# A change to a kernel

A Trainium2 kernel in raw Bass. Each change is traced through the code before it is run; then its result is given, and at the end why.

## The inputs

From the reference program:

~~~python
D_MODEL = 1024
BATCH = 1
SEQ = 256
DEPTH = 1
D_MIX = D_MODEL
D_CONF = D_MIX // 4
D_ATT = D_MIX // 4
D_SC = D_MIX // 4
D_POOL = D_MIX - D_CONF - D_ATT - D_SC
HEAD_DIM = 64
N_ATT_HEADS = D_ATT // HEAD_DIM
CONF_KERNEL = 31
SC_KERNEL = 3
POOL_WINDOWS = (2, 4, 8, 16)
N_POOL_GROUPS = len(POOL_WINDOWS)
POOL_GROUP_DIM = D_POOL // N_POOL_GROUPS
D_FF = 4 * D_MODEL
D_PLE = 256
Q_BLOCK = 128
EPS = 1e-6
SPLITS = (2 * D_CONF, D_ATT, D_ATT, D_ATT, N_ATT_HEADS, D_SC, D_SC, D_SC, D_POOL)
D_IN = sum(SPLITS)
SPLIT_IDX = tuple(int(s) for s in np.cumsum(SPLITS)[:-1])
DEPTH_2 = 2
N_EVEN = (DEPTH_2 + 1) // 2
N_ODD = DEPTH_2 // 2
ROPE_THETA = 10000.0
MLA_HEADS = 8
MLA_Q_LORA = 384
MLA_KV_LORA = 256
MLA_NOPE = 64
MLA_ROPE = 32
MLA_V = 64
DIFF_HEADS = 4
DIFF_HD = 64
DIFF_V = 2 * DIFF_HD
A_IN = MLA_Q_LORA + MLA_KV_LORA + MLA_ROPE + 2 * DIFF_HEADS * 2 * DIFF_HD + DIFF_HEADS * DIFF_V
A_MIX = MLA_HEADS * MLA_V + DIFF_HEADS * DIFF_V
SSM_HEADS = 8
def setup_inputs(seed=0):
    out = dict(first_inputs(seed))
    for name, value in second_inputs(seed + 1).items():
        if name != "x":
            out[name + "_2"] = value
    return out
def setup_inputs(seed=0):
    import zlib
    import numpy as np
    out = dict(_drawn_inputs(seed))
    spreads = {}
    factors = {'b_forget': 8.0,
     'conf_ln_g': 2.872,
     'conf_ln_b': 7.677,
     'pool_scale': 2.773,
     'g_ple_pre': 5.235,
     'a_q_norm_2': 8.0,
     'a_kv_norm_2': 8.0,
     'a_lq1_2': 5.757,
     'a_lk1_2': 200.0,
     'a_subln_2': 9.11,
     's_conv_b_2': 6.762,
     's_d_2': 200.0,
     's_norm_2': 39.65,
     'h_g_norm_2': 72.714,
     'h_lower_bound_2': 8.0,
     'norm_ffn_2': 5.936,
     'a_lq2_2': 5.433,
     'a_lk2_2': 4.901,
     's_dt_bias_2': 8.0,
     's_a_log_2': 8.0}
    for name, (base, spread) in spreads.items():
        noise = np.random.default_rng([zlib.crc32(name.encode()), seed]).standard_normal(out[name].shape)
        drawn = base * np.exp(spread * noise) if base else spread * noise
        out[name] = jnp.asarray(drawn.astype(out[name].dtype))
    for name, factor in factors.items():
        out[name] = (out[name] * factor).astype(out[name].dtype)
    return out
~~~

## The kernel

This version passes the check below. Parts that the changes do not touch are left out, as marked.

~~~python
from contextlib import ExitStack
import numpy as np
import concourse.bass as bass
from concourse import mybir
ALU = mybir.AluOpType
ACT = mybir.ActivationFunctionType
F32 = mybir.dt.float32
F32R = mybir.dt.float32r
BF16 = mybir.dt.bfloat16
I32 = mybir.dt.int32
AX = mybir.AxisListType.X
EPS = 1e-6
LAMBDA0 = 0.8 - 0.6 * float(np.exp(-0.3 * 0))
NEG = -1e30
NRAW = 3
# ... lines 16 to 18 left out
TAPS = 31
# ... lines 20 to 58 left out
        self.semaphore, self.value, self.now, self.filled = semaphore, {}, {}, False
    def up(self, name, *step):
        s, by = STEPS_OF.get(name, name), 16 if name.startswith("dma") else 1
        n = self.now.get(s, 0) + by
        self.now[s] = n
        assert self.value.setdefault((name, step), n) == n, (name, step)
        return self.semaphore(s), by
    def at(self, name, *step):
        return self.semaphore(STEPS_OF.get(name, name)), self.value[name, step] if self.filled else 1
# ... lines 68 to 75 left out
HALF = (slice(0, 512), slice(512, 1024))
def tokens(tb):
    return slice(128 * tb, 128 * tb + 128)
def program(nc, D, out):
    with ExitStack() as ctx:
# ... lines 81 to 88 left out
        up, at = tally.up, tally.at
# ... lines 90 to 101 left out
        raw = [sb(f"raw{i}", [128, 2048]) for i in range(NRAW)]
# ... lines 103 to 177 left out
        on = hsf[:, 1152:1664].rearrange("p (a b) -> p a b", a=2)
# ... lines 179 to 206 left out
        slots = []
        def slot(src, kt, n):
            slots.append((src, kt, n))
            return len(slots) - 1
# ... lines 211 to 217 left out
        SEG = {"a": 0, "b": 256, "q": 512, "k": 768, "v": 1024, "h": 1284, "sb": 1540, "c": 1796, "p": 2052}
        S = {}
        for n in ("a", "b", "q", "k", "v", "p", "h", "c", "sb"):
            S[n] = cols(w_in, SEG[n], 256)
        S["out"] = {i: krows(D["w_out"], 2 * i, 2) for i in (3, 2, 1, 0)}
        def mlp_slots(n, ups, down):
            got = [[] for _ in range(n)]
            for j in range(n + 3):
                if j < n:
                    got[j] += [cols(w, 256 * j, 256) for w in ups]
                if j >= 3:
                    got[j - 3] += [krows(down, 2 * (j - 3), 2)]
            return [y[:-1] for y in got], [y[-1] for y in got]
        UP, DOWN = {}, {}
        UP["ff"], DOWN["ff"] = mlp_slots(16, [D["w_up"]], D["w_down"])
        S["proj"] = krows(D["w_ple_proj"], 0, 2)
        S["gate"] = [krows(D["w_ple_gate"], 2 * i, 2) for i in range(4)]
        aw = D["a_w_in_2"]
        for n, c in (("dq", 672), ("dk", 1184)):
            S[n] = [kcols(aw, 4 * i, 4, c, 512) for i in range(2)]
        S["lat"] = [kcols(aw, 2 * i, 2, 0, 672) for i in range(4)]
        S["dv"] = [kcols(aw, 4 * i, 4, 1696, 512) for i in range(2)]
        S["uq"] = [cols(D["a_w_uq_2"], 384 * i, 384) for i in range(2)]
        S["ukv"] = krows(D["a_w_ukv_2"], 0, 2)
        S["aout"] = {i: krows(D["a_w_out_2"], 2 * i, 2) for i in (2, 3, 0, 1)}
        UP["f0"], DOWN["f0"] = mlp_slots(11, [D["ffn_gate_0"], D["ffn_up_0"]], D["ffn_down_0"])
        sw = D["s_w_in_2"]
        S["z"] = [kcols(sw, 4 * i, 4, 0, 512) for i in range(2)]
        S["hi"] = [kcols(sw, 4 * i, 4, 2568, 512) for i in range(2)]
        S["hf"] = [cols(sw, 2056 + 256 * i, 256) for i in range(2)]
        S["xbc"] = [cols(sw, 512 + 256 * i, 256) for i in range(4)]
        S["hq"] = [cols(sw, 1544 + 256 * i, 256) for i in range(2)]
# ... lines 250 to 257 stand in the diff
            return wh[i % NW][:, 0:slots[i][1] * slots[i][2]]
        def low_of(i):
            return wl[i % NW][:, 0:slots[i][1] * slots[i][2]]
        GAIN = [P(n, 0, 8) for n in ("g_mix_pre", "g_mlp_pre", "g_ple_pre", "nm0", "nf0", "nm1", "nf1")]
        ROW = {1: rows[:, 0, :], 2: rows[:, 1, :], 3: rows[:, 0, :]}
        ROW_READY = {1: ("dma_row0", 0), 2: ("dma_row1", 0), 3: ("dma_row0", 1)}
        ACC = {1: ((6, 0), (7, 2)), 2: ((6, 0), (3, 1)), 3: ((7, 2), (3, 1)), 4: ((4, 2), (7, 3)), 5: ((7, 1), (0, 2)),
               6: ((5, 2), (7, 1)), 7: ((7, 6), (0, 2))}
        TURN = {0: ((0, 1), (2, 3)), 1: ((4, 5), (6, 0)), 2: ((7, 2), (4, 5)), 3: ((6, 0), (6, 0)), 4: ((1, 0), (4, 2)),
                5: ((6, 5), (6, 5)), 6: ((6, 0), (5, 2))}
        LAST = {1: S["out"][0], 2: DOWN["ff"][15], 3: S["gate"][3], 4: S["aout"][1], 5: DOWN["f0"][10], 6: S["sout"][3],
                7: DOWN["f1"][10]}
        def sums_ready(n, tb, half):
            return at("pe_slot", LAST[n]) if (tb, half) == (1, 1) else at("pe_sums", n, tb, half)
        HEADS = {"ff": 4, "f0": 2, "f1": 2}
        HEAD = {"ff": ((3, 1), (4, 5)), "f0": ((6, 5), (1, 0)), "f1": ((3, 4), (6, 0))}
        RING = {"ff": ((7, 2), (4, 5)), "f0": ((3, 4), (6, 5)), "f1": ((1, 5), (3, 4))}
        NORM = {"ff": 1, "f0": 4, "f1": 6}
        def steps(i):
            if i >= 8:
                return ("logits", "exp", "scale", "turn", "mix")
            return ("logits", "exp", "scale") + (("sub", "turn", "mix", "norm", "back") if i % 2 else ())
        def tick(t, do):
            for i in range(15, -1, -1):
                if 0 <= t - i < len(steps(i)) and steps(i)[t - i] in do:
                    do[steps(i)[t - i]](i)
        LOGIT_BANK = (6, 2, 0, 4, 1, 2, 3, 5, 3, 7, 6, 3, 7, 5, 0, 1)
        TURN_BANK = {1: 0, 3: 2, 5: 4, 7: 2, 8: 4, 9: 1, 10: 3, 11: 4, 12: 6, 13: 0, 14: 5, 15: 0}
        MIX_BANK = {1: 1, 3: 2, 5: 5, 7: 6, 8: 0, 9: 1, 10: 2, 11: 5, 12: 6, 13: 1, 14: 6, 15: 5}
        BACK_BANK = {1: (1, 0), 3: (1, 0), 5: (4, 2), 7: (7, 3)}
        LEVEL_BANK = {0: (7, 7), 1: (2, 5), 2: (6, 0), 3: (2, 5), 4: (6, 0), 5: (3, 4), 6: (6, 0), 7: (3, 4), 8: (6, 0)}
        SEG_BANK = (3, 4, 3, 4, 3, 4, 3, 4)
        XBC_BANK = (2, 5, 6, 0)
        def tensor(e):
# ... lines 292 to 299 left out
            def weight(i):
                return [y.rearrange("p (k n) -> p k n", k=slots[i][1]) for y in (high_of(i), low_of(i))]
            def feat(i, o):
                wH, wL = weight(i)
                kt, nt = slots[i][1], slots[i][2] // 128
                e.wait_ge(*at("act_high", i))
                for t in range(nt):
                    c, y = slice(128 * t, 128 * t + 128), o[:, 256 * t:256 * t + 256]
                    for x in (xh, xl):
                        for k in range(kt):
                            mm(y, wH[:, k, c], x[:, k, :], x is xh and k == 0, False)
                    if t == 0:
                        e.wait_ge(*halves_ready(i))
                    for k in range(kt):
                        d = mm(y, wL[:, k, c], xh[:, k, :], False, k == kt - 1)
                d.then_inc(*up("pe_slot", i))
            def feat_parts(i, banks):
                wH, wL = weight(i)
                kt = slots[i][1]
                e.wait_ge(*at("act_high", i))
                for t in range(2):
                    c = slice(128 * t, 128 * t + 128)
                    for k in range(kt):
                        mm(ps[banks[t]][:, :], wH[:, k, c], xhl[:, k, :, :], k == 0, False)
                    if t == 0:
                        e.wait_ge(*halves_ready(i))
                    for k in range(kt):
                        d = mm(ps[banks[t]][:, 0:256], wL[:, k, c], xh[:, k, :], False, k == kt - 1)
                d.then_inc(*up("pe_slot", i))
            def tok(i, outs, tb, k0=0, first=True, final=True, x=(xh, xl), x_low=None):
                wH, wL = weight(i)
                kt, s = slots[i][1], tokens(tb)
                if tb == 0:
                    e.wait_ge(*at("act_high", i))
                for o, c in outs:
                    for k in range(kt):
# ... lines 336 to 338 left out
                for o, c in outs:
                    for k in range(kt):
                        mm(o, x[1][:, k0 + k, s], wH[:, k, c], False, False)
                if tb == 0:
                    e.wait_ge(*halves_ready(i))
                for o, c in outs:
                    for k in range(kt):
                        d = mm(o, x[0][:, k0 + k, s], wL[:, k, c], False, final and k == kt - 1)
# ... lines 347 to 360 left out
            def project_half(n, sl, i, tb, half, x_low=None):
                s, c, o = tokens(tb), HALF[half], ps[ACC[n][tb][half]][:, :]
                wH, wL = weight(sl[i])
                if (tb, half) == (0, 0):
                    e.wait_ge(*at("act_high", sl[i]))
# ... lines 366 to 371 left out
                if (tb, half) == (0, 0):
                    e.wait_ge(*halves_ready(sl[i]))
# ... lines 374 to 376 left out
            def project_end(n, sl, tb, half, order):
                s, c, o = tokens(tb), HALF[half], ps[ACC[n][tb][half]][:, :]
                for i in order[2:]:
                    wH, wL = weight(sl[i])
                    if (tb, half) == (0, 0):
                        e.wait_ge(*at("act_high", sl[i]))
# ... lines 383 to 385 left out
                    if (tb, half) == (0, 0):
                        e.wait_ge(*halves_ready(sl[i]))
# ... lines 388 to 405 left out
            def first_mixer():
# ... lines 407 to 411 left out
                for n, (w, x) in enumerate(((wH, xh), (wH, xl), (wL, xh))):
                    for t in range(2):
                        if n == 0:
                            e.wait_ge(*(at("act_high", 0) if t else at("act_first_high")))
                        elif n == 2:
                            e.wait_ge(*(halves_ready(S["a"]) if t else at("dve_first_low")))
# ... lines 418 to 533 left out
            def ffn(l):
# ... lines 535 to 550 left out
                def down_end(tb, half):
                    for j in range(n - 3, n):
                        wH, wL = weight(down[j])
                        if (tb, half) == (0, 0):
                            e.wait_ge(*halves_ready(down[j]))
# ... lines 556 to 640 left out
            def gate():
# ... lines 642 to 648 left out
                for i in order[:3]:
                    project(3, S["gate"], i, 0, order, at("dve_xl", 2, 0, 1) if i == order[0] else None)
                e.wait_ge(*at("act_embed", 0, 1))
                norm_turn(2, 1)
                for half in range(2):
                    project_half(3, S["gate"], 3, 0, half)
                e.wait_ge(*at("act_xh", 2, 1, 1))
                for i in order[:3]:
                    project(3, S["gate"], i, 1, order, at("dve_xl", 2, 1, 1) if i == order[0] else None)
                project_half(3, S["gate"], 3, 1, 0)
                e.wait_ge(*at("act_embed", 1, 1))
                norm_turn(3, 0)
                project_half(3, S["gate"], 3, 1, 1)
# ... lines 662 to 674 left out
            def attention():
                e.wait_ge(*at("act_gate", 1, 1))
                wide(3, ("dq", "dk"), {"dq": (3, 1), "dk": (7, 2)})
# ... lines 678 to 793 left out
                e.wait_ge(*halves_ready(S["ukv"]))
# ... lines 795 to 980 left out
                project(6, sl, 0, 1, order, at("dve_mix3_low", 0, 1))
                e.wait_ge(*at("dve_mix3_low", 1, 0))
                for half in range(2):
                    project_end(6, sl, 0, half, order)
                gated_turn(1)
                project(6, sl, 1, 1, order)
                e.wait_ge(*at("dve_mix3_low", 1, 1))
                project_end(6, sl, 1, 0, order)
                norm_turn(6, 0)
                project_end(6, sl, 1, 1, order)
            first_mixer()
            ffn("ff")
            gate()
            attention()
            ffn("f0")
            recurrent()
            ffn("f1")
        def scalar(e):
            squares = []
            def square(step, src, acc, scale):
                i, n = len(squares) % 2, src.shape[1]
                if len(squares) >= 2:
                    e.wait_ge(*at("act_square", *squares[-2]))
                squares.append(step)
                e.activation(junk[:, 512 * i:512 * i + n], src, ACT.Square, scale=scale, accum_out=acc).then_inc(
                    *up("act_square", *step))
            high = [0]
            def highs(upto):
                while high[0] <= min(upto, len(slots) - 1):
                    i = high[0]
                    e.wait_ge(*at(f"dma_raw{i % NRAW}", i))
# ... lines 1012 to 1017 stand in the diff
                    e.wait_ge(*at("dve_xf", n, tb, c))
                    e.activation(xh[:, 4 * c:4 * c + 4, tokens(tb)], xf[:, 4 * c:4 * c + 4, tokens(tb)], ACT.Copy).then_inc(
                        *up("act_xh", n, tb, c))
            def part_high(t0, t1, tb, step):
                e.activation(xh[:, t0:t1, tokens(tb)], xf[:, t0:t1, tokens(tb)], ACT.Copy).then_inc(*up("act_part_high", *step))
            def norm_squares(n, tb):
                for c in range(2):
                    if n == 0:
                        e.wait_ge(*at(f"dma_h{tb}"))
                    else:
                        e.wait_ge(*at("dve_h", n, tb, c))
                    square(("norm", n, tb, c), h[:, tb, HALF[c]], st[:, 3 * tb + c:3 * tb + c + 1], 1.0 / 32)
            def post_squares(n, tb):
                for c in range(2):
                    if n < 3:
                        e.wait_ge(*sums_ready(n, tb, c))
                        src = ps[ACC[n][tb][c]][:, :]
                    else:
                        e.wait_ge(*at("dve_embed", tb, c))
                        src = e0[:, tb, HALF[c]]
                    square(("post", n, tb, c), src, st[:, 6 + 3 * tb + c:7 + 3 * tb + c], 1.0 / 32)
            def softplus(who, x, a, u, w, l):
                e.wait_ge(*at("dve_softplus", who, "x"))
                e.activation(a, x, ACT.Abs).then_inc(*up("act_softplus", who, "abs"))
                e.wait_ge(*at("act_softplus", who, "abs"))
                e.activation(u, a, ACT.Exp, scale=-1.0).then_inc(*up("act_softplus", who, "exp"))
                e.wait_ge(*at("dve_softplus", who, "1+u"))
                e.wait_ge(*at("act_square", *squares[-1]))
                e.activation(l, w, ACT.Ln).then_inc(*up("act_softplus", who, "log"))
                e.wait_ge(*at("act_softplus", who, "log"))
                e.wait_ge(*at("dve_softplus", who, "kept"))
                e.activation(w, l, ACT.Exp, scale=-1.0).then_inc(*up("act_softplus", who, "inverse"))
            def tap(k):
# ... lines 1051 to 1054 left out
                e.activation(cacc[:, 1, :] if k == 0 else tap_ring[:, k % 6, :], upad[:, 1, k:k + 256], ACT.Identity,
                             scale=P("dw", TAPS + k)).then_inc(*up("act_tap", k))
            def first_mixer():
# ... lines 1058 to 1060 left out
                for c in range(2):
                    e.activation(hs[:, 1, HALF[c]], h[:, 1, HALF[c]], ACT.Identity, scale=st[:, 5:6]).then_inc(*up("act_hs", c))
# ... lines 1063 to 1065 left out
                for t in range(2):
                    x, y = (z.rearrange("p (k n) -> p k n", k=8)[:, :, 128 * t:128 * t + 128] for z in (raw_of(0), high_of(0)))
                    e.activation(y, x, ACT.Copy).then_inc(*(up("act_high", 0) if t else up("act_first_high")))
# ... lines 1069 to 1072 left out
                for i, (o, c) in enumerate(((idb, C_ID), (mab, C_MA), (mtb, C_MT))):
                    e.activation(o[:, :], C(c), ACT.Copy).then_inc(*up("act_masks", i))
# ... lines 1075 to 1084 left out
                for i in range(2):
                    r = slice(64 * i, 64 * i + 64)
                    e.activation(qm.rearrange("p (t i) n -> p t i n", i=2)[r, :, i, :],
                                 ps[7][r, :].rearrange("p (t n) -> p t n", t=2), ACT.Copy, scale=0.125).then_inc(*up("act_q", i))
# ... lines 1089 to 1091 left out
                e.activation(kT, ps[0][:, :].rearrange("p (t n) -> p t n", t=2), ACT.Copy).then_inc(*up("act_k"))
                highs(7)
                e.wait_ge(*at("pe_slot", S["v"]))
                e.activation(vs, ps[1][:, :].rearrange("p (t n) -> p t n", t=2), ACT.Copy).then_inc(*up("act_v"))
                highs(8)
                e.wait_ge(*at("pe_slot", S["p"]))
                e.activation(pv, ps[2][:, :].rearrange("p (t n) -> p t n", t=2), ACT.Copy).then_inc(*up("act_pool_v"))
                highs(9)
                e.wait_ge(*at("pe_slot", S["h"]))
                e.activation(hsb, ps[3][:, :], ACT.Copy).then_inc(*up("act_short_h"))
                highs(10)
                for t in range(2):
                    e.wait_ge(*at("pe_band", t))
                    for i in range(2):
                        r = slice(64 * i, 64 * i + 64)
                        e.activation(dT[r, t, :], ps[(5, 4)[t]][r, 256 * i:256 * i + 256], ACT.Copy).then_inc(
# ... lines 1108 to 1114 left out
                def forget_turned(i):
# ... lines 1116 to 1118 left out
                    e.activation(PTf[:, i % 3, :], ps[(4, 3, 5, 4)[i]][:, 0:384], ACT.Copy).then_inc(*up("act_forget_turned", i))
                def forget_out(i):
                    r = slice(64 * (i % 2), 64 * (i % 2) + 64)
                    e.wait_ge(*at("pe_forget_mixed", i))
                    e.activation(xf[r, 2 + i // 2, :], ps[(1, 3, 5, 1)[i]][r, 0:256], ACT.Copy).then_inc(
                        *up("act_forget_out", i))
                def forget_probs(i):
                    c = 64 + 6 * i
                    e.wait_ge(*at("dve_forget_inverse", i))
                    for q, (lo, hi) in enumerate(((0, 128), (128, 384))):
                        d = e.activation(Pf[:, i, lo:hi], Pf[:, i, lo:hi], ACT.Identity, scale=st[:, c + 4 + q:c + 5 + q])
                    d.then_inc(*up("act_forget_probs", i))
                e.wait_ge(*at("pe_pool"))
                for t in range(2):
                    e.activation(xf[:, 6 + t, :], ps[2][:, 256 * t:256 * t + 256], ACT.Identity, scale=P("pool_scale", t)).then_inc(
# ... lines 1134 to 1143 left out
                for t in range(2):
                    e.activation(scv[:, t, :], cpad[:, t, 0:256], ACT.Identity, scale=P("sc", 3 * t)).then_inc(
# ... lines 1146 to 1169 left out
                for t in range(2):
                    e.activation(csq[:, t, :], cacc[:, t, :], ACT.Silu, scale=P("ln_g", t), bias=P("ln_b", t)).then_inc(
# ... lines 1172 to 1174 left out
                e.activation(xf[:, 0:2, :], ps[3][:, :].rearrange("p (t n) -> p t n", t=2), ACT.Copy).then_inc(
# ... lines 1176 to 1187 left out
            def ffn(l):
# ... lines 1189 to 1195 left out
                def head_turned(tb, t0, m, b):
                    e.wait_ge(*at("pe_head_turned", l, tb, t0))
                    e.activation(f6[:, t0 % 6:t0 % 6 + m, tokens(tb)], ps[b][:, 0:128 * m].rearrange("p (k n) -> p k n", k=m),
                                 ACT.Copy).then_inc(*up("act_head_high", l, tb, t0))
# ... lines 1200 to 1220 left out
                for j in range(head, n):
# ... lines 1222 to 1231 left out
                    e.activation(fh[:, j % 3, :], fb[:, j % 2, :], ACT.Copy).then_inc(*up("act_hidden_high", l, j))
                    if l == "ff" and j == n - 4:
                        e.wait_ge(*at("dma_pT"))
                        e.activation(phl[0][:, :, :], pT, ACT.Copy).then_inc(*up("act_p_high"))
                highs(down[n - 1] + 1)
            def gate():
                def embed(tb):
                    e.wait_ge(*(at("pe_slot", S["proj"]) if tb else at("pe_proj")))
                    for c in range(2):
                        e.activation(e0[:, tb, HALF[c]], ps[((4, 5), (6, 0))[tb][c]][:, :], ACT.Copy).then_inc(
# ... lines 1242 to 1248 left out
                highs(S["gate"][1])
                post_squares(2, 1)
                highs(S["gate"][2])
# ... lines 1252 to 1254 left out
                highs(S["gate"][3])
# ... lines 1256 to 1261 left out
                highs(S["dk"][0])
# ... lines 1263 to 1266 left out
                highs(S["dk"][1])
            def attention():
# ... lines 1269 to 1271 left out
                for j in range(2):
                    for tb in range(2):
                        s, v = tokens(tb), ps[((3, 7), (1, 2))[j][tb]][:, :].rearrange("p (k n) -> p k n", k=4)
                        e.wait_ge(*at("pe_roped", j, tb))
                        if j == 0:
                            for i in range(2):
                                r = slice(64 * i, 64 * i + 64)
                                e.activation(dqm.rearrange("p (k i) n -> p k i n", i=2)[r, :, i, s], v[r], ACT.Copy).then_inc(
                                    *up("act_dq", tb, i))
                        else:
                            e.activation(dkT[:, :, s], v, ACT.Copy).then_inc(*up("act_dk", tb))
# ... lines 1283 to 1286 left out
                for tb in range(2):
                    for c in range(2):
                        e.activation(lat[:, tb, 336 * c:336 * c + 336], ps[((4, 5), (6, 0))[tb][c]][:, 0:336], ACT.Copy).then_inc(
# ... lines 1290 to 1294 left out
                def map_exp(i):
                    c, o = 64 + 6 * (i % 5), ps[LOGIT_BANK[i]]
                    scale = 96.0 ** -0.5 if i >= 8 else 0.125
# ... lines 1298 to 1300 left out
                    for q, (lo, hi) in enumerate(((0, 128), (128, 384))):
                        e.activation(Pm[:, i % 5, lo:hi], o[:, lo:hi], ACT.Exp, scale=scale, bias=st[:, c + q:c + q + 1],
                                     accum_out=st[:, c + 2 + q:c + 3 + q]).then_inc(*up("act_exp", i, q))
                def map_turned(i):
# ... lines 1305 to 1313 left out
                    e.activation(o, ps[TURN_BANK[i]][:, 0:384], ACT.Copy).then_inc(*up("act_map_turned", i))
                def map_out(i):
# ... lines 1316 to 1323 left out
                    else:
                        r = slice(64 * (i % 2), 64 * (i % 2) + 64)
                        e.activation(xf[r, (i - 8) // 2, :], o[r, 0:256], ACT.Copy).then_inc(*up("act_latent_out", i))
# ... lines 1327 to 1334 left out
                for tb in range(2):
                    e.activation(dvs[:, tb, :], ps[(3, 1)[tb]][:, :], ACT.Copy).then_inc(*up("act_dv", tb))
# ... lines 1337 to 1341 left out
                for i in range(2):
# ... lines 1343 to 1345 left out
                    for tb in range(2):
                        v = ps[((7, 5), (6, 3))[tb][i]][:, 0:384].rearrange("p (a b) -> p a b", a=4)
                        o = qf[:, tb, 384 * i:384 * i + 384].rearrange("p (a b) -> p a b", a=4)
                        e.activation(o[:, :, 0:64], v[:, :, 0:64], ACT.Copy).then_inc(*up("act_q_latent", i, tb))
# ... lines 1350 to 1353 left out
                for tb in range(2):
                    kv = kf[:, tb, :].rearrange("p (a b) -> p a b", a=8)
                    e.activation(kv[:, :, 0:64], ps[(7, 6)[tb]][:, :].rearrange("p (a b) -> p a b", a=8), ACT.Copy).then_inc(
                        *up("act_k_latent", tb))
                    e.activation(vm[:, tb, :], ps[(4, 5)[tb]][:, :], ACT.Copy).then_inc(*up("act_v_latent", tb))
                tick(6, do)
                for c in range(2):
                    for j, o in enumerate((qT, kT2)):
                        for tb in range(2):
                            e.wait_ge(*at("pe_qk_turned", j, tb, c))
                            e.activation(o[0:96, 4 * c:4 * c + 4, tokens(tb)],
                                         ps[((0, 7), (4, 6))[tb][j]][0:96, :].rearrange("p (k n) -> p k n", k=4),
                                         ACT.Copy).then_inc(*up("act_qk_turned", j, tb, c))
# ... lines 1367 to 1404 left out
            def recurrent():
                e.wait_ge(*at("dve_bound"))
                e.activation(st[:, 8:12], st[:, 12:16], ACT.Sigmoid).then_inc(*up("act_bound", 0))
                e.activation(st[:, 16:20], st[:, 12:16], ACT.Sigmoid, scale=-1.0).then_inc(*up("act_bound", 1))
# ... lines 1409 to 1412 left out
                def hi_copy(tb):
                    e.wait_ge(*(at("pe_slot", S["hi"][1]) if tb else at("pe_wide", "hi")))
                    e.activation(hiv[:, tb, :], ps[(7, 1)[tb]][:, :], ACT.Copy).then_inc(*up("act_hi", tb))
# ... lines 1416 to 1425 left out
                for i in range(2):
# ... lines 1427 to 1429 left out
                    e.activation(hk[:, 2 * i:2 * i + 2, :], v, ACT.Sigmoid, scale=-1.0).then_inc(*up("act_keys", i))
# ... lines 1431 to 1437 left out
                for i in range(4):
                    e.wait_ge(*at("pe_slot", S["xbc"][i]))
                    e.activation(xf[:, 2 * i:2 * i + 2, :], ps[XBC_BANK[i]][:, :].rearrange("p (t n) -> p t n", t=2),
                                 ACT.Copy).then_inc(*up("act_xbc", i))
# ... lines 1442 to 1461 left out
                for tb in range(2):
                    e.wait_ge(*at("pe_xs", tb))
                    e.activation(xs[:, tb, :], ps[(7, 1)[tb]][:, :], ACT.Copy).then_inc(*up("act_xs", tb))
                decay(1)
                for g in range(2):
                    e.wait_ge(*at("pe_cb", g))
                    e.activation(cbs[:, g, :], ps[(2, 5)[g]][:, 0:384], ACT.Copy).then_inc(*up("act_cb", g))
# ... lines 1469 to 1472 left out
                e.activation(ST2, ps[7][:, :].rearrange("p (h n) -> p h n", h=4), ACT.Copy).then_inc(*up("act_between"))
# ... lines 1474 to 1491 left out
                    e.activation(shg[:, tb, :], ps[(2, 5)[tb]][:, :], ACT.Silu).then_inc(*up("act_silu", tb))
                e.wait_ge(*at("dve_mix3_x", 0, 0))
                part_high(0, 4, 0, (6, 0, 0))
                e.wait_ge(*at("dve_weighed", 7))
                for tb in range(2):
                    e.wait_ge(*at("pe_gated", tb))
                    e.activation(ov[:, tb, :], ps[(6, 0)[tb]][:, :], ACT.Square).then_inc(*up("act_gated_square", tb))
                e.wait_ge(*at("dve_mix3_x", 0, 1))
                part_high(0, 4, 1, (6, 0, 1))
                highs(S["sout"][3])
                for tb in range(2):
                    e.wait_ge(*at("dve_mix3_x", 1, tb))
                    part_high(4, 8, tb, (6, 1, tb))
                norm_squares(6, 0)
                highs(UP["f1"][0][0])
                norm_high(6, 0)
                highs(UP["f1"][1][0])
                norm_squares(6, 1)
                highs(UP["f1"][1][1])
            first_mixer()
            ffn("ff")
            gate()
            attention()
            ffn("f0")
            between()
            recurrent()
            ffn("f1")
            norm_squares(7, 0)
            norm_squares(7, 1)
        def vector(e):
            low = [0]
# ... lines 1523 to 1528 stand in the diff
            def low_part(t0, t1, tb):
                s = tokens(tb)
                return e.tensor_tensor(xl[:, t0:t1, s], xf[:, t0:t1, s], xh[:, t0:t1, s].bitcast(F32), ALU.subtract)
            def gained(t0, m, tb, bank, gain):
                return e.tensor_tensor(xf[:, t0:t0 + m, tokens(tb)], ps[bank][:, 0:128 * m].rearrange("p (k n) -> p k n", k=m),
                                       gain.unsqueeze(2).to_broadcast([128, m, 128]), ALU.mult)
            def norm_mean(n, tb):
                e.wait_ge(*at("act_square", "norm", n, tb, 1))
                e.tensor_scalar(st[:, 3 * tb + 2:3 * tb + 3], st[:, 3 * tb:3 * tb + 1], st[:, 3 * tb + 1:3 * tb + 2], EPS,
                                ALU.add, ALU.add).then_inc(*up("dve_mean", "norm", n, tb))
            def norm_scale(n, tb):
                e.wait_ge(*at("pool_rstd", "norm", n, tb))
                for c in range(2):
                    e.tensor_scalar(hs[:, tb, HALF[c]], h[:, tb, HALF[c]], st[:, 3 * tb + 2:3 * tb + 3], None,
                                    ALU.mult).then_inc(*up("dve_hs", n, tb, c))
            def norm_rows(n, tb):
                norm_mean(n, tb)
                norm_scale(n, tb)
            def norm_columns(n, tb):
                for c in range(2):
                    e.wait_ge(*at("pe_turned", n, tb, c))
                    gained(4 * c, 4, tb, TURN[n][tb][c], GAIN[n][:, 4 * c:4 * c + 4]).then_inc(*up("dve_xf", n, tb, c))
            def norm_low(n, tb):
                norm_columns(n, tb)
                norm_columns_low(n, tb)
            def norm_columns_low(n, tb):
                for c in range(2):
                    e.wait_ge(*at("act_xh", n, tb, c))
                    low_part(4 * c, 4 * c + 4, tb).then_inc(*up("dve_xl", n, tb, c))
            def post_rows(n, tb, between=None):
                if n == 3:
# ... lines 1560 to 1567 left out
                e.tensor_scalar(r, st[:, 6 + 3 * tb:7 + 3 * tb], st[:, 7 + 3 * tb:8 + 3 * tb], EPS, ALU.add, ALU.add).then_inc(
# ... lines 1569 to 1575 left out
                for c in range(2):
                    e.wait_ge(*at("dve_post", n, tb, c))
                    e.scalar_tensor_tensor(h[:, tb, HALF[c]], hs[:, tb, HALF[c]], r, h[:, tb, HALF[c]], ALU.mult,
                                           ALU.add).then_inc(*up("dve_h", n, tb, c))
            def residual(n, tb):
                for c in range(2):
                    e.wait_ge(*sums_ready(n, tb, c))
                    e.tensor_tensor(h[:, tb, HALF[c]], h[:, tb, HALF[c]], ps[ACC[n][tb][c]][:, :], ALU.add).then_inc(
                        *up("dve_h", n, tb, c))
            def softplus(who, x, a, u, w, l):
                e.wait_ge(*at("act_softplus", who, "exp"))
                e.tensor_scalar(w, u, 1.0, None, ALU.add).then_inc(*up("dve_softplus", who, "1+u"))
                e.wait_ge(*at("dve_softplus", who, "1+u"))
                e.tensor_scalar(a, w, -1.0, None, ALU.add).then_inc(*up("dve_softplus", who, "kept"))
# ... lines 1590 to 1595 left out
                e.tensor_tensor(a, a, l, ALU.add).then_inc(*up("dve_softplus", who, "mended"))
                e.wait_ge(*at("dve_softplus", who, "mended"))
                e.scalar_tensor_tensor(x, x, 0.0, a, ALU.max, ALU.add).then_inc(*up("dve_softplus", who, "y"))
            QB = ((0, 128), (128, 384))
            def first_mixer():
                def taps(t, a, b):
                    o = cacc[:, t, :]
                    for k in range(a, b):
# ... lines 1604 to 1607 left out
                        else:
                            e.wait_ge(*(at("pool_tap", BEGUN - 1) if (t, k) == (1, BEGUN) else at("dve_tap", t, k - 1)))
                            e.scalar_tensor_tensor(o, x, w, o, ALU.mult, ALU.add).then_inc(*up("dve_tap", t, k))
# ... lines 1611 to 1616 left out
                for t in range(2):
                    x, y, z = (z.rearrange("p (k n) -> p k n", k=8)[:, :, 128 * t:128 * t + 128]
                               for z in (raw_of(0), high_of(0), low_of(0)))
                    e.wait_ge(*(at("act_high", 0) if t else at("act_first_high")))
                    e.tensor_tensor(z, x, y.bitcast(F32), ALU.subtract).then_inc(*(up("dve_lo", 0) if t else up("dve_first_low")))
                low[0] = 1
# ... lines 1623 to 1633 left out
                e.tensor_scalar(fx, ps[6][R, 0:256], P("bf")[R], -1.0, ALU.add, ALU.mult).then_inc(
# ... lines 1635 to 1641 left out
                e.tensor_tensor_scan(fa, fu, fx, 0.0, ALU.mult, ALU.add).then_inc(*up("dve_forget_sum"))
# ... lines 1643 to 1693 left out
                for t in range(2):
                    for k in (1, 2):
                        e.wait_ge(*(at("act_short_tap", t) if k == 1 else at("dve_short_tap", t, k - 1)))
                        e.scalar_tensor_tensor(scv[:, t, :], cpad[:, t, k:k + 256], P("sc", 3 * t + k), scv[:, t, :], ALU.mult,
                                               ALU.add).then_inc(*up("dve_short_tap", t, k))
# ... lines 1699 to 1733 left out
            def ffn(l):
# ... lines 1735 to 1754 left out
                def add_parts(j, which, x, banks):
                    e.wait_ge(*at("pe_slot", ups[j][which]))
                    for t in range(2):
                        e.tensor_reduce(x[:, j % 2, 256 * t:256 * t + 256], ps[banks[t]][:, :].rearrange("p (a b) -> p b a", a=2),
                                        AX, ALU.add).then_inc(*up("dve_sum", l, j, which, t))
# ... lines 1760 to 1808 left out
            def gate():
                post_rows(2, 0)
                norm_rows(2, 0)
                lows(S["gate"][1])
                norm_low(2, 0)
                lows(S["gate"][2])
                post_rows(2, 1)
                norm_rows(2, 1)
                lows(S["gate"][3])
# ... lines 1818 to 1823 left out
                post_rows(3, 1, lambda: lows(S["dk"][0]))
                norm_mean(3, 1)
                norm_scale(3, 1)
                lows(S["dk"][1])
            def attention():
                ropes = []
                def rope(key, dst, src, tb, nh, half, a):
# ... lines 1831 to 1833 left out
                    x1, x2 = src[:, :, 0:half], src[:, :, half:2 * half]
# ... lines 1835 to 1844 left out
                    e.tensor_tensor(dst[:, :, half:2 * half], u[2], u[3], ALU.add).then_inc(*up("dve_rope", *key))
                norm_low(3, 1)
                for tb in range(2):
                    for j, n in enumerate(("dq", "dk")):
# ... lines 1849 to 1853 left out
                for i in range(2):
# ... lines 1855 to 1859 left out
                    e.tensor_reduce(st[:, 48 + i:49 + i], lam[:, 0:64], AX, ALU.add).then_inc(*up("dve_lambda", "dot", i))
                lows(S["lat"][2] + 4)
                for tb in range(2):
                    for i, n in enumerate((384, 256)):
                        c = 36 + 4 * tb + 2 * i
                        e.wait_ge(*at("act_square", "latent", tb, i))
                        e.tensor_scalar(st[:, c + 1:c + 2], st[:, c:c + 1], 1.0 / n, EPS, ALU.mult, ALU.add).then_inc(
# ... lines 1867 to 1873 left out
                def lambda_weights():
# ... lines 1875 to 1878 left out
                    e.tensor_scalar(st[:, 52:53], st[:, 52:53], LAMBDA0, None, ALU.add).then_inc(*up("dve_lambda", "lambda"))
# ... lines 1880 to 1912 left out
                def map_sub(i):
                    e.wait_ge(*at("dve_map", i))
                    e.tensor_tensor(Pm[:, i % 5, :], Pm[:, i % 5, :], Pm[:, (i - 1) % 5, :], ALU.add).then_inc(
                        *up("dve_map_diff", i))
                def map_mean(i):
                    if i < 8:
# ... lines 1919 to 1922 left out
                        e.tensor_scalar(st[:, c:c + 2], st[:, c:c + 2], 1.0 / 128, st[:, 56:57], ALU.mult, ALU.add).then_inc(
# ... lines 1924 to 1934 left out
                do = {"exp": map_max, "scale": map_scale, "sub": map_sub, "mix": map_mean, "norm": map_norm, "back": map_back}
# ... lines 1936 to 2008 left out
            def recurrent():
# ... lines 2010 to 2013 left out
                e.tensor_scalar(dr[R, 0, :], ps[0][R, 0:256], P("dtb")[R], None, ALU.add).then_inc(
# ... lines 2015 to 2024 left out
                e.tensor_tensor_scan(T2[R, :], dr[R, 2, :], dr[R, 1, :], 0.0, ALU.mult, ALU.add).then_inc(*up("dve_dt_sum"))
# ... lines 2026 to 2028 left out
                for i in range(2):
                    for t in (2 * i, 2 * i + 1):
                        e.wait_ge(*at("act_forget", i))
                        e.tensor_scalar(G[:, t, :], G[:, t, :], st[:, 16 + t:17 + t], st[:, 8 + t:9 + t], ALU.mult,
                                        ALU.add).then_inc(*up("dve_forget_gate", t))
# ... lines 2034 to 2041 left out
                def conv(i):
                    e.wait_ge(*at("act_xbc", i))
                    for t in (2 * i, 2 * i + 1):
                        e.tensor_scalar(xb[:, t, :], xf[:, t, :], P("cw", 4 * t + 3), None, ALU.mult).then_inc(
                            *up("dve_conv_tap", t, 3))
                        for k in (2, 1):
                            e.wait_ge(*at("dve_conv_tap", t, k + 1))
                            e.scalar_tensor_tensor(xb[:, t, 3 - k:256], xf[:, t, 0:253 + k], P("cw", 4 * t + k),
                                                   xb[:, t, 3 - k:256], ALU.mult, ALU.add).then_inc(*up("dve_conv_tap", t, k))
                        e.wait_ge(*at("dve_conv_tap", t, 1))
                        e.scalar_tensor_tensor(xb[:, t, 3:256], xf[:, t, 0:253], P("cw", 4 * t), xb[:, t, 3:256], ALU.mult,
                                               ALU.add).then_inc(*up("dve_conv", t))
                e.wait_ge(*at("act_log_forget"))
                e.wait_ge(*at("dve_ones"))
                for t in range(4):
                    e.tensor_tensor_scan(G[:, t, :], ones, lg[:, t, :], 0.0, ALU.mult, ALU.add).then_inc(*up("dve_decay_sum", t))
# ... lines 2058 to 2101 left out
                def state_gated(tb):
# ... lines 2103 to 2108 left out
                    e.tensor_tensor(y, y, ps[(7, 1)[tb]][:, :], ALU.add).then_inc(*up("dve_state_sum", tb))
# ... lines 2110 to 2112 left out
                def state_mean(tb):
                    e.wait_ge(*at("act_square", "state", tb, 1))
                    e.tensor_scalar(st[:, 4 + 2 * tb:6 + 2 * tb], st[:, 2 * tb:2 * tb + 2], 1.0 / 256, EPS, ALU.mult,
                                    ALU.add).then_inc(*up("dve_mean", "state", tb))
# ... lines 2117 to 2127 left out
                def gated_mean(tb):
                    e.wait_ge(*at("act_gated_square", tb))
                    e.tensor_reduce(st[:, 20 + 4 * tb:24 + 4 * tb], ov[:, tb, :].rearrange("p (a b) -> p a b", a=4), AX,
                                    ALU.add).then_inc(*up("dve_gated_sum", tb))
                    e.wait_ge(*at("dve_gated_sum", tb))
                    e.tensor_scalar(st[:, 28 + 4 * tb:32 + 4 * tb], st[:, 20 + 4 * tb:24 + 4 * tb], 1.0 / 128, EPS, ALU.mult,
                                    ALU.add).then_inc(*up("dve_mean", "gated", tb))
# ... lines 2135 to 2191 left out
                lows(UP["f1"][0][0])
                norm_low(6, 0)
                lows(UP["f1"][0][1])
                residual(6, 1)
                lows(UP["f1"][1][0])
                norm_mean(6, 1)
                lows(UP["f1"][1][1])
                norm_scale(6, 1)
            first_mixer()
            ffn("ff")
            gate()
            attention()
            ffn("f0")
            between()
            recurrent()
            ffn("f1")
            for tb in range(2):
                residual(7, tb)
                e.wait_ge(*at("act_square", "norm", 7, tb, 1))
                r = st[:, 3 * tb + 2:3 * tb + 3]
                e.tensor_scalar(r, st[:, 3 * tb:3 * tb + 1], st[:, 3 * tb + 1:3 * tb + 2], EPS, ALU.add, ALU.add).then_inc(
                    *up("dve_mean", "norm", 7, tb))
                e.wait_ge(*at("dma_row1", 1))
                e.wait_ge(*at("pool_rstd", "norm", 7, tb))
                for c in range(2):
                    e.scalar_tensor_tensor(hs[:, tb, HALF[c]], h[:, tb, HALF[c]], r, rows[:, 1, HALF[c]], ALU.mult,
                                           ALU.mult).then_inc(*up("dve_out", tb, c))
        def gpsimd(e):
            def rstd(x, *step):
                e.wait_ge(*at("dve_mean", *step))
                e.tensor_tensor(x, x, P("mhalf", 0, x.shape[1]), ALU.pow).then_inc(*up("pool_rstd", *step))
            def norm_rstd(n, tb):
# ... lines 2224 to 2229 stand in the diff
            norm_rstd(0, 0)
            norm_rstd(0, 1)
            e.dma_start(cst[:, 128:C_N], D["cst"][:, 128:C_N]).then_inc(*up("dma_cst"))
            wfv = D["w_in"][:, 1280:1284].rearrange("(k p) n -> p k n", p=128)
            e.wait_ge(*at("pool_zero", 1))
            e.dma_start(wf[:, :, 0:4], wfv).then_inc(*up("dma_wf", 0))
            e.dma_start(wf[:, :, 32:36], wfv).then_inc(*up("dma_wf", 1))
            e.dma_start(band, D["band"]).then_inc(*up("dma_band"))
            e.dma_start(wpw, D["w_conf_pw"].rearrange("(k p) n -> p k n", p=128)).then_inc(*up("dma_pw"))
            for g in range(4):
                r = slice(64 * (g % 2), 64 * (g % 2) + 64)
                e.dma_start(wpb[r, g // 2, r], D["w_pool"][g]).then_inc(*up("dma_wp", g))
            e.dma_start(rows[:, 0, :], D["g_mix_post"].partition_broadcast(128)).then_inc(*up("dma_row0", 0))
            e.dma_start(rows[:, 1, :], D["g_mlp_post"].partition_broadcast(128)).then_inc(*up("dma_row1", 0))
            e.dma_start(srow[:, :], D["srow"].partition_broadcast(128)).then_inc(*up("dma_srow"))
            for k in range(1, BEGUN):
                e.wait_ge(*at("act_tap", k))
                if k > 1:
                    e.wait_ge(*at("pool_tap", k - 1))
                e.tensor_tensor(cacc[:, 1, :], cacc[:, 1, :], tap_ring[:, k % 6, :], ALU.add).then_inc(*up("pool_tap", k))
            for tb in range(2):
                post_rstd(1, tb)
                norm_rstd(1, tb)
            e.wait_ge(*at("dve_post", 1, 1, 1))
            e.dma_start(rows[:, 0, :], D["g_ple_post"].partition_broadcast(128)).then_inc(*up("dma_row0", 1))
# ... lines 2255 to 2268 stand in the diff
                    rstd(st[:, c:c + 1], "latent", tb, i)
            for i in (1, 3, 5, 7):
                c = 58 + 3 * (i // 2 % 2)
                rstd(st[:, c:c + 2], "diff", i)
            for n in (4, 5):
                for tb in range(2):
                    norm_rstd(n, tb)
            e.memset(T2, 0.0).then_inc(*up("pool_zero_dt"))
            e.dma_start(wdt, D["s_w_in_2"][:, 1536:1544].rearrange("(k p) n -> p k n", p=128)).then_inc(*up("dma_wdt"))
            e.dma_start(hm, D["hmask"]).then_inc(*up("dma_hm"))
            def part(n):
                m = 128 if n == 0 else LEVELS[n - 1]
                g3, d3 = (x.rearrange("p (b m) -> p b m", m=2 * m) for x in (G.rearrange("p a b -> p (a b)"), Dd[:, n % 2, :]))
                ref = g3[:, :, m - 1:m].to_broadcast([128, 1024 // (2 * m), m])
                if n >= 2:
                    e.wait_ge(*at("dve_weighed", n - 2))
                e.tensor_tensor(d3[:, :, 0:m], ref, g3[:, :, 0:m], ALU.subtract)
                e.tensor_tensor(d3[:, :, m:2 * m], g3[:, :, m:2 * m], ref, ALU.subtract).then_inc(*up("pool_parted", n))
            e.wait_ge(*at("dve_decay_sum", 3))
            part(0)
            part(1)
            part(2)
            part(3)
            part(4)
            part(5)
            part(6)
            part(7)
            for tb in range(2):
                rstd(st[:, 4 + 2 * tb:6 + 2 * tb], "state", tb)
            for tb in range(2):
                rstd(st[:, 28 + 4 * tb:32 + 4 * tb], "gated", tb)
            for n in (6, 7):
                for tb in range(2):
                    norm_rstd(n, tb)
        def sync(e):
            for tb in range(2):
                e.dma_start(h[:, tb, :], D["x"][tokens(tb), :]).then_inc(*up(f"dma_h{tb}"))
            e.dma_start(prm[:, :], D["prm"]).then_inc(*up("dma_prm"))
# ... lines 2307 to 2313 stand in the diff
                    e.wait_ge(*at("dve_out", tb, c))
                    e.dma_start(out[tokens(tb), HALF[c]], hs[:, tb, HALF[c]]).then_inc(*up("dma_out", tb, c))
            e.wait_ge(*at("dma_out", 1, 1))
        for walk in (sync, tensor, scalar, vector, gpsimd):
            walk(Idle())
        tally.fill()
        block = ctx.enter_context(nc.Block())
        @block.sync
        def _(e):
            sync(e)
        @block.tensor
        def _(e):
            tensor(e)
        @block.scalar
        def _(e):
            scalar(e)
        @block.vector
        def _(e):
            vector(e)
        @block.gpsimd
        def _(e):
            gpsimd(e)
def constants():
    f = np.float32
    i = np.arange(128)
    c = np.zeros((128, C_N), f)
    c[:, C_ID:C_ID + 128] = np.eye(128, dtype=f)
    c[:, C_MA:C_MA + 128] = np.where(i[None, :] > i[:, None], f(NEG), f(0))
    c[:, C_MT:C_MT + 128] = np.where(i[None, :] < i[:, None], f(NEG), f(0))
    c[:, C_ONE:C_ONE + 128] = f(1.0 / 256)
    for n in range(8):
        c[n, C_SEL + 128 * n:C_SEL + 128 * n + 128] = 1
    pos = np.arange(256, dtype=f)
    for dim, at in ((32, 0), (64, 32)):
        inv = (f(1) / np.power(f(10000.0), np.arange(0, dim, 2, dtype=f) / f(dim))).astype(f)
        ang = (pos[:, None] * inv[None, :]).astype(f)
        for tb in range(2):
# ... lines 2351 to 2366 left out
def kernel(**inputs):
# ... lines 2368 to 2376 left out
    for name, src in (("g_mix_pre", a["g_mix_pre"][0]), ("g_mlp_pre", a["g_mlp_pre"][0]), ("g_ple_pre", a["g_ple_pre"][0]),
# ... lines 2378 to 2382 left out
        put(name, tiles(src))
    for name, src in (("dw", a["w_conf_dw"][0]), ("sc", a["w_sc"][0]), ("cw", a["s_conv_w_2"][0])):
        k, n = src.shape
        put(name, src.reshape(k, n // 128, 128).transpose(2, 1, 0).reshape(128, -1))
# ... lines 2387 to 2414 left out
~~~

## The check

Each version is built for the chip and then run in the instruction-level simulator with its race detector on. The run must end, and the outputs must be finite and agree with the reference within bounds. A version can fail by a data race, a semaphore race, a deadlock, NaN or inf, wrong values, a read of memory that it has not written, or a refusal by the build. The simulator fills memory that was never written with NaN and refuses most reads of bytes that still belong to an earlier tile. The race detector takes semaphore waits and drains, with what follows from them, as order. Queue order serves between TensorE's matmuls and transposes, except in the row-tile case below; on another engine it does not order a compute instruction's write after an earlier compute instruction's read, whatever the distance. It also counts as data races, when nothing orders them, two engines on one PSUM bank and 32-partition quadrant, reads included; two matmuls from different row tiles of one tiling mode into one bank and quadrant; and two Pool instructions in which different Q7 cores both read or both write the same 16 partitions, the cores being counted from each operand's start partition. A wait on an engine's compute instruction covers its earlier compute instructions. Most reads of SBUF or PSUM bytes last written under another tensor's name are refused, padding included.

## Change 1, to the kernel above

~~~diff
--- before.py
+++ after.py
@@ -250,8 +250,9 @@
         S["hg"] = [kcols(sw, 4 * i, 4, 3080, 512) for i in range(2)]
         S["sout"] = {i: krows(D["s_w_out_2"], 2 * i, 2) for i in (0, 1, 2, 3)}
         UP["f1"], DOWN["f1"] = mlp_slots(11, [D["ffn_gate_1"], D["ffn_up_1"]], D["ffn_down_1"])
+        ADDED = (S["gate"][1], S["gate"][2], S["dk"][0])
         def halves_ready(i):
-            return at("dve_lo", i)
+            return at("dma_low", i) if i in ADDED else at("dve_lo", i)
         def raw_of(i):
             return raw[i % NRAW][:, 0:slots[i][1] * slots[i][2]]
         def high_of(i):
@@ -1012,6 +1013,9 @@
                     if i >= NW:
                         e.wait_ge(*at("pe_slot", i - NW))
                     e.activation(high_of(i), raw_of(i), ACT.Copy).then_inc(*up("act_high", i))
+                    if i in ADDED:
+                        e.wait_ge(*at("act_high", i))
+                        e.activation(low_of(i), high_of(i).bitcast(F32), ACT.Copy, scale=-1.0).then_inc(*up("act_negative", i))
                     high[0] += 1
             def norm_high(n, tb):
                 for c in range(2):
@@ -1523,6 +1527,9 @@
             def lows(upto):
                 while low[0] <= min(upto, len(slots) - 1):
                     i = low[0]
+                    if i in ADDED:
+                        low[0] += 1
+                        continue
                     e.wait_ge(*at("act_high", i))
                     e.tensor_tensor(low_of(i), raw_of(i), high_of(i).bitcast(F32), ALU.subtract).then_inc(*up("dve_lo", i))
                     low[0] += 1
@@ -2224,6 +2231,10 @@
                 rstd(st[:, 3 * tb + 2:3 * tb + 3], "norm", n, tb)
             def post_rstd(n, tb):
                 rstd(st[:, 8 + 3 * tb:9 + 3 * tb], "post", n, tb)
+            def low_added(i):
+                src, kt, n = slots[i]
+                e.wait_ge(*at("act_negative", i))
+                e.dma_start(low_of(i).rearrange("p (k n) -> p k n", k=kt), src, accum_op=ALU.add).then_inc(*up("dma_low", i))
             for i, x in enumerate((wf, wpb, upad, qm, cpad, NCt, CQ)):
                 e.memset(x, 0.0).then_inc(*up("pool_zero", i))
             e.wait_ge(*at("dma_prm"))
@@ -2255,14 +2266,19 @@
             e.dma_start(pT, D["pT"].rearrange("(k p) n -> p k n", p=128)).then_inc(*up("dma_pT"))
             e.wait_ge(*at("dve_hidden_low", "ff", 15))
             e.memset(dqm, 0.0).then_inc(*up("pool_zero_q"))
-            for tb in range(2):
-                post_rstd(2, tb)
-                norm_rstd(2, tb)
+            post_rstd(2, 0)
+            norm_rstd(2, 0)
+            low_added(S["gate"][1])
+            low_added(S["gate"][2])
+            post_rstd(2, 1)
+            norm_rstd(2, 1)
             e.wait_ge(*at("dve_post", 2, 1, 1))
             e.dma_start(rows[:, 1, :], D["norm_final_2"].partition_broadcast(128)).then_inc(*up("dma_row1", 1))
-            for tb in range(2):
-                post_rstd(3, tb)
-                norm_rstd(3, tb)
+            post_rstd(3, 0)
+            norm_rstd(3, 0)
+            low_added(S["dk"][0])
+            post_rstd(3, 1)
+            norm_rstd(3, 1)
             for tb in range(2):
                 for i in range(2):
                     c = 37 + 4 * tb + 2 * i
@@ -2307,7 +2323,8 @@
             e.dma_start(cst[:, 0:128], D["cst"][:, 0:128]).then_inc(*up("dma_ident"))
             for i, (src, kt, n) in enumerate(slots):
                 if i >= NRAW:
-                    e.wait_ge(*halves_ready(i - NRAW))
+                    j = i - NRAW
+                    e.wait_ge(*(at("act_high", j) if j in ADDED else at("dve_lo", j)))
                 e.dma_start(raw_of(i).rearrange("p (k n) -> p k n", k=kt), src).then_inc(*up(f"dma_raw{i % NRAW}", i))
             for tb in range(2):
                 for c in range(2):
~~~

### Trace

1. Hunks in order.
 - `ADDED` holds three slot numbers (gate[1], gate[2], dk[0]). `halves_ready` returns `at("dma_low", i)` for them.
 - `highs` gains an ACT write of `low_of(i)` = -high and a counter `act_negative`.
 - `lows` skips ADDED slots.
 - `low_added` is a Pool DMA with `accum_op=ALU.add` into `low_of(i)`, counted on `dma_low`.
 - Pool calls it twice between the (2,0) and (2,1) rstd pairs, and once between (3,0) and (3,1).
 - The sync raw loop waits on `act_high` instead of `dve_lo` for ADDED slots.

2. Slot numbers. `S["proj"]` is one slot; call it p. Then gate[0..3] = p+1..p+4. The next appends are dq (p+5, p+6) and dk (p+7, p+8). So ADDED = (p+2, p+3, p+7).

3. Arithmetic. Is the low part still raw - high? ACT writes `low_of(i)` from `high_of(i).bitcast(F32)` with scale -1.0, and the DMA adds `src`, the same slice that the raw load takes. The sum is src - high, the quantity that `tensor_tensor(... ALU.subtract)` made. The negated value is already rounded, so it should survive the write. The formula closes.

4. Legality of the new operands. The accumulating DMA is issued from gpsimd, and the Trainium skill's DMA page ties accumulate and cast to that path. Source and destination are [128, kt, n], with partitions in dim 0. The `wl` declaration is left out, so how the builder treats its dtype under accumulate cannot be read. Nothing printed gives a refusal.

5. Does the ACT write of `low_of(i)` race with the previous tenant, slot i-NW? Before it stands `e.wait_ge(*at("pe_slot", i - NW))`, and PE's `pe_slot` comes after its low-half matmuls, which waited `halves_ready`. The added `e.wait_ge(*at("act_high", i))` orders the ACT read of high after its write. Closed.

6. Is the DMA's read-modify-write ordered after the ACT write? `e.wait_ge(*at("act_negative", i))` stands directly before the `dma_start`. The next tenant, i+NW, is written after `act_high(i+NW)`, which waits `pe_slot(i)`. PE raises that only after waiting `dma_low`. Closed for these bytes.

7. Raw buffers. For ADDED j the vector engine no longer reads `raw_of(j)`; only ACT does, in the instruction that raises `act_high`. The sync wait on `at("act_high", j)` therefore covers the only reader. Raw p+5 waits act_high(p+2), p+6 waits act_high(p+3), and p+10 waits act_high(p+7). Closed.

8. Count of `dve_lo`. The tally skips ADDED slots in `lows`, and every printed wait is by (name, step). `fill` follows the Idle walk, so values stay consistent, provided that no left-out line asks `dve_lo` of an ADDED slot.

9. Could Pool deadlock? It sits at low_added(p+2) and then at low_added(p+3) before post_rstd(2,1).
 - ACT reaches highs(gate[1]), then `post_squares(2, 1)`, then highs(gate[2]). `post_squares(2, 1)` needs only the FFN sums.
 - Raw p+3 needs dve_lo(p), whose slot precedes the gate slots.
 - The vector engine reaches post_rows(2, 1) without needing the added halves.
 - For dk[0], ACT's `highs(S["dk"][0])` needs pe_slot(p+7-NW), a gate slot or earlier, which does not depend on rstd (3,1).
No cycle appears in the printed lines.

10. Semaphore `dma_low`. `up` uses `s, by = STEPS_OF.get(name, name), 16 if name.startswith("dma") else 1`. The name carries no index, unlike `f"dma_raw{i % NRAW}"` or `f"dma_h{tb}"`, and STEPS_OF is not edited. So the three DMAs share one semaphore, with values:
 - gate[1]: 16
 - gate[2]: 32
 - dk[0]: 48
Can gate[2]'s DMA be in flight while PE still waits for 16?

11. Pool's own order is DMA(p+2), wait act_negative(p+3), DMA(p+3). Nothing on Pool waits for `dma_low` to reach 16. ACT's negative for p+3 needs dma_raw for p+3, pe_slot(p+3-NW) and its own preceding stream.

12. Could pe_slot(p+3-NW) supply the missing order? NW is in a left-out line, but PE's printed order bounds it. `gate` projects order[:3] for tb=0, then `project_half(3, S["gate"], 3, 0, half)`, and only later the tb=1 products over the same slots. All four gate slots are therefore resident at once, and NW is at least 4. Then p+3-NW is at most p-1, an ff slot, finished before PE waits for any gate low half.

13. Could ACT's stream between the two highs supply it? The printed sequence is `highs(S["gate"][1])`, `post_squares(2, 1)`, `highs(S["gate"][2])`. The middle call waits `sums_ready(2, 1, c)`, which is `pe_sums` or `pe_slot` of DOWN["ff"][15], and earlier squares. None of these follows PE's wait on the gate[1] low half. The lines left out at 1252-1254 come after, so they cannot order it.

14. Consequence. DMA(p+3) may be issued while DMA(p+2) is still landing. The Trainium skill's DMA page says that the 16 increments come from engines that finish independently. It adds that with two DMAs in flight on one semaphore, a wait for the first's total can pass on the second's early increments. For example, 12 increments from p+2 and 4 from p+3 give 16 while four engines' share of gate[1]'s low half is still -high. Being on one queue does not order completion.

15. Is there a wait for 16 to be met this way? PE waits `halves_ready(i)` for each weight at its tb=0 product. The body of `project` is left out, but every printed helper waits it before reading wL. If `order` put gate[2] before gate[1], PE would wait for 32 first, and the wait for 16 would be harmless. The `order` line is left out; the loading order gate[1], gate[2] points to the ascending one.

16. Do other shared DMA semaphores contradict this? `dma_out` is waited only at its last step (1,1). `dma_row0` step 1 is issued after `at("dve_post", 1, 1, 1)`, a consumer of the first row load. In-flight raw loads have NRAW separate names. None of these supports an intermediate wait with a second DMA in flight.

17. Third DMA, dk[0]. It is issued after norm_rstd(3,0), which follows the first-half gate sums and so PE's waits for 16 and 32. Its increments cannot fill those. Its own wait, 48, is the full total. Clean.

18. Weighing. The data paths of raw, high and low are ordered if each wait means what its step says, and no cycle was found. The wait for 16 on `dma_low` can be met by a mixture of gate[1] and gate[2] increments, and no printed line separates the two DMAs. The detector should name that as a semaphore race, ahead of the stale bytes it could let PE read. Smaller risks are a build refusal of the accumulating operand and an `order` that hides the fault. The forecast is a semaphore race.

Verdict before the run: it fails with a semaphore race (chance of passing: 17 in 100).

### Result

The version failed with a semaphore race.

~~~text
SemaphoreRace: PE (I-2227) waits for semaphore $132 dma_low >= 16, which can be met by Pool (I-9518) (incremented it to 16) and also by Pool (I-9520) (incremented it to 32): on hardware the wait may pass after either.
~~~

## Trying a fix

Steps 10 to 14 found this: PE's I-2227 wait for `dma_low >= 16` counts Pool's I-9518 (gate[1], to 16), while I-9520 (gate[2], to 32) was issued without any wait for it. Pool must see each total before issuing the next `low_added` DMA.

~~~diff
--- before.py
+++ after.py
@@ -2235,4 +2235,6 @@
                 src, kt, n = slots[i]
                 e.wait_ge(*at("act_negative", i))
+                if i != ADDED[0]:
+                    e.wait_ge(*at("dma_low", ADDED[ADDED.index(i) - 1]))
                 e.dma_start(low_of(i).rearrange("p (k n) -> p k n", k=kt), src, accum_op=ALU.add).then_inc(*up("dma_low", i))
             for i, x in enumerate((wf, wpb, upad, qm, cpad, NCt, CQ)):
~~~

Pool now issues gate[2] after 16 and dk[0] after 32, so every uncounted increment follows the counted ones. Each new wait depends only on a DMA already issued, adds no semaphore and changes no count, so it closes no cycle. What remains is a fault that the race hid: an order formerly carried by the skipped `dve_lo` waits, or the rounding of the accumulated low part. That leaves passing likely. Chance of passing: 77 in 100.

The patched version passed the check.

The pass confirms that the two waits close the race; the patched version was not run on a chip. The patch cures the fault and keeps all three DMAs. It gives up the overlap of the first two, and `post_rstd(2, 1)` now stands behind gate[1]'s landing. "Pool must see each total" says too much: a semaphore per DMA would also do, and by step 17 dk[0]'s wait for 32 is likely unneeded.

## Why change 1 failed

The rule that decides the case is in the Trainium skill's DMA page: with two DMAs in flight on one semaphore, the later one's early engine completions can fill the count. A chip would be harmed: PE could read a low half still partly holding -high. Before the change these halves were counted on `dve_lo`, raised by one engine in its own order as each subtraction completed, so a lower total could not borrow from a later slot.

The trace in hindsight. Steps 10 to 14 decided it and hold. Step 12 inferred a buffer depth of at least 4 from printed calls, with NW left out. Step 15 left `order` open; the message settles that a wait for 16 exists which the second DMA can also meet. Step 4's doubt over the accumulating operand and step 9's over deadlock are settled for the check by the patched version's pass, which keeps that operand and Pool's order. Step 17's clean third DMA agrees with the message, which names only 16 and 32; no run tested it without the added wait.

To carry over. When a change adds several DMAs on one semaphore with a wait for each running total, check that each later DMA is ordered after the wait for the earlier total, or after all the increments that this wait counts; either order is enough. Otherwise give each DMA its own semaphore.
